# A change to a kernel

A Trainium2 kernel in raw Bass for eight cores. Each change is traced through the code before it is run; then its result is given, and at the end why.

## The inputs

From the reference program:

~~~python
D_MODEL = 1024
BATCH = 4
SEQ = 4096
DEPTH = 2
DEC_BATCH = 32
DEC_SEQ = 32
PAST_LEN = 4096
CHUNK = 64
N_MIXERS = 2
N_ATTN_LAYERS = (DEPTH + 1) // 2
N_GMLP_LAYERS = DEPTH // 2
HEAD_DIM = 64
N_HEADS = D_MODEL // HEAD_DIM
N_KV_HEADS = 4
GQA_GROUP = N_HEADS // N_KV_HEADS
WINDOW = 128
WIN_CHUNKS = WINDOW // CHUNK
QKV_DIM = (N_HEADS + 2 * N_KV_HEADS) * HEAD_DIM
GMLP_CHUNK = 128
GMLP_HALF = 3 * D_MODEL
GMLP_GROUPS = 8
GMLP_GROUP_DIM = GMLP_HALF // GMLP_GROUPS
D_FF = 4 * D_MODEL
PLE_DIM = 256
EPS = 1e-6
NEG_INF = -1e30
kernel_name = 'hybrid_swa_sink_gmlp_stream_step'
def setup_inputs(seed: int = 0) -> dict:
    key = jax.random.key(seed)
    ks = jax.random.split(key, 24)
    f32 = jnp.float32
    nrm = lambda k, shape, scale: jax.random.normal(k, shape, f32) * scale
    win_rows = min(WINDOW, PAST_LEN)
    return {
        'x_prompt': nrm(ks[0], (BATCH, SEQ, D_MODEL), 1.0),
        'x_sample': nrm(ks[1], (DEC_BATCH, DEC_SEQ, D_MODEL), 1.0),
        'p_prompt': nrm(ks[2], (DEPTH, BATCH, SEQ, PLE_DIM), 1.0),
        'p_sample': nrm(ks[3], (DEPTH, DEC_BATCH, DEC_SEQ, PLE_DIM), 1.0),
        'cache_k': nrm(ks[4], (N_ATTN_LAYERS, DEC_BATCH, win_rows, N_KV_HEADS, HEAD_DIM), 1.0),
        'cache_v': nrm(ks[5], (N_ATTN_LAYERS, DEC_BATCH, win_rows, N_KV_HEADS, HEAD_DIM), 1.0),
        'g_mix': 1.0 + nrm(ks[6], (DEPTH, D_MODEL), 0.05),
        'g_ffn': 1.0 + nrm(ks[7], (DEPTH, D_MODEL), 0.05),
        'g_ple': 1.0 + nrm(ks[8], (DEPTH, D_MODEL), 0.05),
        'attn_w_qkv': nrm(ks[9], (N_ATTN_LAYERS, D_MODEL, QKV_DIM), D_MODEL ** -0.5),
        'attn_q_norm': 1.0 + nrm(ks[10], (N_ATTN_LAYERS, HEAD_DIM), 0.05),
        'attn_k_norm': 1.0 + nrm(ks[11], (N_ATTN_LAYERS, HEAD_DIM), 0.05),
        'attn_sinks': nrm(ks[12], (N_ATTN_LAYERS, N_HEADS), 1.0),
        'attn_w_o': nrm(ks[13], (N_ATTN_LAYERS, N_HEADS * HEAD_DIM, D_MODEL), (N_HEADS * HEAD_DIM) ** -0.5),
        'gmlp_w_uv': nrm(ks[14], (N_GMLP_LAYERS, D_MODEL, 2 * GMLP_HALF), D_MODEL ** -0.5),
        'gmlp_v_norm': 1.0 + nrm(ks[15], (N_GMLP_LAYERS, GMLP_HALF), 0.05),
        'gmlp_w_s': nrm(ks[16], (N_GMLP_LAYERS, GMLP_GROUPS, GMLP_CHUNK, GMLP_CHUNK), 0.5 * GMLP_CHUNK ** -0.5),
        'gmlp_b_s': 1.0 + nrm(ks[17], (N_GMLP_LAYERS, GMLP_GROUPS, GMLP_CHUNK), 0.02),
        'gmlp_w_out': nrm(ks[18], (N_GMLP_LAYERS, GMLP_HALF, D_MODEL), GMLP_HALF ** -0.5),
        'ffn_w1': nrm(ks[19], (DEPTH, D_MODEL, D_FF), D_MODEL ** -0.5),
        'ffn_w2': nrm(ks[20], (DEPTH, D_FF, D_MODEL), D_FF ** -0.5),
        'ple_w_proj': nrm(ks[21], (DEPTH, PLE_DIM, D_MODEL), PLE_DIM ** -0.5),
        'ple_w_gate': nrm(ks[22], (DEPTH, D_MODEL, D_MODEL), D_MODEL ** -0.5),
    }
~~~

## The kernel

This version passes the check below. Parts that the changes do not touch are left out, as marked.

~~~python
from contextlib import ExitStack
import numpy as np
import concourse.bass as bass
import concourse.mybir as mybir
from concourse.bass_utils import run_bass_kernel_spmd
F32 = mybir.dt.float32
BF16 = mybir.dt.bfloat16
AF = mybir.ActivationFunctionType
ALU = mybir.AluOpType
AX = mybir.AxisListType
EPS = 1e-6
N_HEADS = 16
SLOPES = [2.0 ** (-8.0 * (h + 1) / N_HEADS) for h in range(N_HEADS)]
NEG = -32768.0
NST = 2
TPS = 8
TP = TPS * 128
TMAX = TP + 128
NTOK = NST * TP + 128
NWB = 6
SLOT = 4096
AW = 73728 // 2
CN_G = 0
CN_QK = 48
CN_QS = 50
CN_SINK = 58
CN_VG = 74
CN_N = 98
GCOL = {"n0": 0, "nh": 0, "gn": 8, "fn0": 16, "fn1": 24, "pn0": 32, "pn1": 40}
def groups_of(st):
    return [(0, 512), (512, 512)] + ([(TP, 128)] if st == NST - 1 else [])
def tiles_of(t0, n):
    return range(t0 // 128, (t0 + n) // 128)
def by_chunk(ph, gi):
    return ph in ("gn", "n0", "nh")
def pooled(ph, gi):
    return ph == "nh" or ph == "n0" and gi != 0
def norm_tail(st, ph, gi, lag=0):
    out = [[] for _ in range(lag)] + [([] if by_chunk(ph, gi) else [("nm", st, ph, gi)]) + [("rs", st, ph, gi)]]
    if not ph.startswith("fn"):
        out += [[("ap", st, ph, gi, c), ("ap", st, ph, gi, c + 1)] for c in range(0, 8, 2)]
    return out
def unslot(slots):
    return [s for slot in slots for s in slot]
def pairwise(x, y):
    n = max(len(x), len(y))
    return [(x[i] if i < len(x) else []) + (y[i] if i < len(y) else []) for i in range(n)]
def merged(*parts):
    live = [[list(p), float(t), 0.0] for p, t in parts]
    out = []
    while live:
        s = min(live, key=lambda x: x[2] / x[1])
        if not s[0]:
            live.remove(s)
            continue
        steps, cost = s[0].pop(0)
        s[2] += cost
        out += steps
    return out
def flat(bundles):
    return [s for steps, _ in bundles for s in steps]
def small(gi):
    return gi in ("h", 2)
def head_job(kind, st, gi, c):
    return (kind, st, gi, c // 4 * 4 if small(gi) else c)
def qkv_bundles(st, gi, n, halo=False):
    out, wait = [], []
    if small(gi):
        jobs = [("kp", st, gi, 0)] + ([] if halo else [("qp", st, gi, 0), ("qp", st, gi, 4)])
        for j in jobs:
            out.append(([j + (0,)] + wait, 2048))
            out.append(([j + (1,)], 2048))
            wait = [("hb",) + j]
            if j[0] == "kp":
                out.append(([("vp", st, gi, 0 if halo else TPS)] + wait, 2048))
                wait = []
        return out + [([], 1024), (wait, 0)]
    lag = 2 if gi == 0 else 1
    for c in [("kp", st, gi, p) for p in range(2)]:
        out.append(([c + (0,), c + (1,)], 8 * n))
        wait.append(("hb",) + c)
    for t in tiles_of(*groups_of(st)[gi]):
        out.append(([("vp", st, gi, t)] + wait[:1], 8 * 256))
        wait = wait[1:]
    for q in [("qp", st, gi, c) for c in range(8)]:
        due = len(wait) - lag + 1
        out.append(([q + (0,)] + wait[:max(due, 0)] + [q + (1,)], 8 * n))
        wait = wait[max(due, 0):] + [("hb",) + q]
    out += [([w], 512) for w in wait]
    return out
def pooled_norm(st, ph, gi):
    out = [[("psq", st, ph, gi, c)] for c in range(2)]
    out += [[("nm", st, ph, gi, c)] + ([("psq", st, ph, gi, c + 2)] if c < 6 else []) for c in range(8)]
    return out + norm_tail(st, ph, gi)
def doubled(slots):
    return [slots[i] + (slots[i + 1] if i + 1 < len(slots) else []) for i in range(0, len(slots), 2)]
def threaded(bundles, slots, first):
    out = []
    for i, (steps, cost) in enumerate(bundles):
        j = i - first
        out.append((steps + (slots[j] if 0 <= j < len(slots) else []), cost))
    return out + [(x, 512) for x in slots[max(0, len(bundles) - first):]]
def attn_bundles(st, tiles):
    units = [(t, g) for t in tiles for g in range(4)]
    out = []
    for i in range(len(units) + 3):
        if i < len(units):
            for half in range(2):
                out.append(([("sc", st) + units[i] + (half,)], 1024))
        if 2 <= i < len(units) + 2:
            out.append(([("pv", st) + units[i - 2]], 1024))
        if i >= 3 and units[i - 3][1] == 3:
            out.append(([("tr", st, units[i - 3][0])], 1024))
    return out
def sample_bundles(st):
    out = []
    for g in range(4):
        out += [([("ss", st, g, kt)], 1024) for kt in range(2)]
        if g:
            out.append(([("spv", st, g - 1)], 1300))
    out += [([], 1024), ([("spv", st, 3)], 1300), ([], 1024), ([("tr", st, TPS)], 1024)]
    return out
def wo_bundles(st, gi, n, wait=()):
    out = []
    for dc in range(8):
        out.append(([("wo", st, gi, dc, 0)], 4 * max(n, 128)))
        steps = [("wo", st, gi, dc, 1), ("cp", st, "fn0", gi, dc), ("sq", st, "fn0", gi, dc)]
        if dc == 1:
            steps += wait
        out.append((steps, 4 * max(n, 128)))
    return out, unslot(norm_tail(st, "fn0", gi))
def blocks8(kind, st, tag, ph, ng):
    seq = [(dc, gi) for dc in range(6) for gi in range(ng)] + [(dc, gi) for gi in range(ng) for dc in (6, 7)]
    out, wait = [], []
    for dc, gi in seq:
        out.append((kind, st) + tag + (dc, gi))
        out += wait
        if kind == "wx":
            out.append(("cp", st, ph, gi, dc))
        out.append(("sq", st, ph, gi, dc))
        wait = unslot(norm_tail(st, ph, gi)) if dc == 7 and gi == 0 else []
    return out, [norm_tail(st, ph, gi, gi if ng == 3 else 1) for gi in range(1, ng)]
def ffn_steps(st, l, wait):
    ng = len(groups_of(st))
    out = []
    for f in range(32):
        for gi in range(ng):
            out.append(("w1", st, l, f, gi))
            out += wait.pop(0) if wait else []
    more, tails = blocks8("w2", st, (l,), "pn%d" % l, ng)
    return out + more, tails
def ple_bundles(st, l, gi, n, wait):
    out = []
    for dc in range(8):
        steps = [("pg", st, l, gi, dc)]
        steps += wait.pop(0) if wait else []
        if l == 0 and dc >= 1:
            steps.append(("sq", st, "gn", gi, dc - 1))
        if l == 0 and dc >= 2:
            steps.append(("nm", st, "gn", gi, dc - 2))
        if dc == 7:
            steps += unslot(wait)
        out.append((steps, 10 * max(n, 128)))
    if l == 1:
        return out, []
    tail = norm_tail(st, "gn", gi)
    return out, [[("sq", st, "gn", gi, 7)], [("nm", st, "gn", gi, 6)], [("nm", st, "gn", gi, 7)] + tail[0]] + tail[1:]
def gate_bundles(st, l, tails):
    grp = groups_of(st)
    out, wait = [], tails[0]
    late = []
    if len(tails) > 1:
        wait, late = pairwise(wait, tails[1][:3]), tails[1][3:]
    for gi in range(len(grp)):
        bundles, wait = ple_bundles(st, l, gi, grp[gi][1], pairwise(wait, late) if gi == 1 else wait)
        out += [list(steps) for steps, _ in bundles]
    return out, wait
def gmlp_steps(st, wait):
    grp = groups_of(st)
    ng = len(grp)
    out = []
    for gi in range(ng):
        for j in range(2):
            for t in tiles_of(*grp[gi]):
                out.append(("vv", st, gi, j, t))
                out += wait.pop(0) if wait else []
    order = [2, 0, 1] if ng == 3 else [0, 1]
    for j in range(2, 8):
        for gi in order:
            out += [("vv", st, gi, j, t) for t in tiles_of(*grp[gi])]
            if j == 7 and gi == 2:
                out.append(("rv", st, gi))
    out += [("rv", st, gi) for gi in range(2)]
    queue = []
    for g in range(8):
        for j in range(3):
            for gi in range(ng):
                out.append(("uu", st, g, j, gi))
                queue.append(("sp", st, g, j, gi))
                if len(queue) > 6:
                    out.append(queue.pop(0))
    out += queue
    more, tails = blocks8("wx", st, (), "fn1", ng)
    return out + more, unslot_pairs(tails)
def unslot_pairs(tails):
    wait = []
    for t in tails:
        wait = pairwise(wait, t)
    return wait
def stage_order(st):
    last = st == NST - 1
    grp = groups_of(st)
    ng = len(grp)
    out = [("begin", st)]
    if st == 0:
        out.append(("clear", 0))
        for c in range(8):
            out += [("sq", 0, "n0", 0, c), ("nm", 0, "n0", 0, c)]
        out += unslot(norm_tail(0, "n0", 0))
        out += flat(threaded(qkv_bundles(0, 0, 512), doubled(pooled_norm(0, "nh", "h")), 9))
        out += flat(qkv_bundles(0, "h", 128, halo=True))
        rest = [(slot, 1600) for slot in pooled_norm(0, "n0", 1)]
    else:
        qkv = threaded(qkv_bundles(st, 0, 512), doubled(pooled_norm(st, "n0", 2)), 0)
        out += flat(threaded(qkv, pooled_norm(st, "n0", 1), 4))
        rest = []
    rest += qkv_bundles(st, 1, 512)
    out += merged((attn_bundles(st, range(0, 4)), 58000), (rest, 74000 if st else 92000))
    wo, wait = wo_bundles(st, 0, 512)
    if last:
        wo = qkv_bundles(st, 2, 128) + wo
    out += merged((attn_bundles(st, range(4, 8)), 58000), (wo, 45000 if last else 33000))
    wo, wait = wo_bundles(st, 1, 512, wait)
    if not last:
        out.append(("halo", st))
        out += flat(wo)
    else:
        out += merged((sample_bundles(st), 18000), (wo, 33000))
        wo, wait = wo_bundles(st, 2, 128, wait)
        out += flat(wo)
    steps, tails = ffn_steps(st, 0, [[], wait])
    out += steps
    gates, wait = gate_bundles(st, 0, tails)
    out += unslot(gates)
    steps, wait = gmlp_steps(st, wait)
    out += steps
    steps, tails = ffn_steps(st, 1, wait)
    out += steps
    gates, _ = gate_bundles(st, 1, tails)
    if not last:
        gates[1].append(("clear", 1))
        for c in range(8):
            gates[3 + c].append(("sq", 1, "n0", 0, c))
            gates[5 + c].append(("nm", 1, "n0", 0, c))
        for i, slot in enumerate(norm_tail(1, "n0", 0)):
            gates[(12, 13, 14, 14, 15)[i]] += slot
    return out + unslot(gates)
ORDER = [s for st in range(NST) for s in stage_order(st)]
class Count:
    def __init__(self):
        self.n = 0
        self.at = {}
    def mark(self, key):
        self.n += 1
        self.at[key] = self.n
    def __getitem__(self, key):
        return self.at[key]
WBLOCKS = []
for _st in range(NST):
    WBLOCKS += [("wkv", _st), ("wq0", _st), ("wq1", _st), ("wo0", _st), ("wo1", _st)]
    for _l in range(2):
        if _l == 1:
            WBLOCKS += [("v%d" % j, _st) for j in range(8)]
            WBLOCKS += [("u%d" % j, _st) for j in range(8)]
            WBLOCKS += [("x%d" % j, _st) for j in range(8)]
        WBLOCKS += [("a%d%d" % (_l, j), _st) for j in range(8)]
        WBLOCKS += [("b%d%d" % (_l, j), _st) for j in range(8)]
        WBLOCKS += [("p%d" % _l, _st), ("g%d0" % _l, _st), ("g%d1" % _l, _st)]
WIDX = {b: i for i, b in enumerate(WBLOCKS)}
def weights_of(s):
    k, st = s[0], s[1]
    if k in ("kp", "vp"):
        return ["wkv"]
    if k == "qp":
# ... lines 285 to 287 left out
    if k == "w1":
        return ["a%d%d" % (s[2], s[3] // 4)]
    if k == "w2":
        return ["b%d%d" % (s[2], s[3])]
    if k == "pg":
        return ["p%d" % s[2], "g%d%d" % (s[2], s[4] // 4)]
    if k == "vv":
        return ["v%d" % s[3]]
    if k == "uu":
# ... lines 297 to 300 left out
BANK = {}
FULL = {}
STAT = Count()
SQ = Count()
RING = {}
RINGREL = {}
PSQ = Count()
PRING = {}
SU = Count()
ACCREL = {}
RS = Count()
AP = Count()
NA = Count()
RH = Count()
AD = Count()
ADREL = {}
HID = Count()
H = Count()
PU = {}
PUREL = {}
PR = Count()
US = Count()
SSQ = Count()
RVD = Count()
RVA = Count()
GN = Count()
VG = Count()
WLAST = {}
def tabulate():
# ... lines 330 to 332 left out
    def take(key, banks, name=None):
        name = name or tuple(banks)
        i = ring.get(name, 0)
        ring[name] = i + 1
        b = banks[i % len(banks)]
        used[b] += 1
        BANK[key] = (b, used[b])
        if key[0] not in ("rs", "hb"):
            filled[b] += 1
            FULL[key] = filled[b]
# ... lines 343 to 347 left out
    for s in ORDER:
        k, st = s[0], s[1]
        if k == "begin":
            pool = [0, 1, 2]
        elif k == "sq":
# ... lines 353 to 365 left out
            if s[4] == 7 and region[1] and not by_chunk(*s[2:4]):
                user[region] = s
        elif k == "psq":
            PSQ.mark(s)
            PRING[PSQ.n] = ("nm",) + s[1:]
        elif k == "cp":
            NA.mark(s)
        elif k == "nm":
            bank = 5 if s[2] == "nh" else 3 if s[2] == "fn0" else 3 + s[3]
            if s[:4] == ("nm", 0, "n0", 1):
                bank = 2
            if len(s) == 4 or s[4] == 0:
# ... lines 378 to 384 left out
        elif k in ("kp", "qp"):
# ... lines 386 to 393 left out
        elif k == "hb":
# ... lines 395 to 397 left out
            AD.mark(s)
            ADREL[AD.n] = ("job", s[1:])
        elif k == "vp":
            take(s, [0, 1, 2, 6, 7] if s[2] == 0 else [0, 1] if s[2] == 2 else pool)
        elif k == "sc":
# ... lines 403 to 407 left out
        elif k in ("pv", "spv"):
            take(s, [6, 7])
        elif k == "tr":
            take(s, [6, 7])
        elif k == "ss":
            take(s, [4, 5, 2])
            if s[3]:
                PU[s] = (s[2], 0)
                PUREL[s] = holder.get(PU[s])
            else:
                PUREL[s] = ("spv", st, s[2] - 2) if s[2] >= 2 else None
        elif k == "wo":
            if s[4] == 0:
                take(s[:4], [0, 1])
        elif k == "w1":
            pool = [0, 1, 2, 6, 7]
            take(s, pool)
            AD.mark(s)
            HID.mark(s)
            ADREL[AD.n] = ("hid", s)
        elif k == "w2":
            take(s, pool)
            H.mark(s)
            user[s[4], False] = s
        elif k == "pg":
            take(s + ("p",), pool)
            take(s + ("g",), pool)
            AD.mark(s)
            H.mark(s)
            ADREL[AD.n] = ("h", s)
        elif k == "vv":
            take(s, pool)
            SSQ.mark(s)
        elif k == "rv":
            for t in tiles_of(*groups_of(st)[s[2]]):
                RVD.mark((st, t))
                if t == TPS:
                    for j in range(8):
                        VG.mark(j)
                GN.mark((st, t))
            RVA.mark(s + ("ln",))
            RVA.mark(s + ("exp",))
        elif k == "uu":
            take(s, pool)
            US.mark(s)
        elif k == "sp":
            take(s, pool)
            PR.mark(s)
        elif k == "wx":
            take(s, pool)
        job = {"pg": s + ("g",)}.get(k, s[:4] if k in ("kp", "qp", "wo") else s)
        for name in weights_of(s):
            WLAST[name, st] = job
tabulate()
UKEY = {n: s[1:] for s, n in US.at.items()}
def build_program():
    nc = bass.Bass("TRN2", target_bir_lowering=False)
    def din(name, shape):
        return nc.dram_tensor(name, list(shape), F32, kind="ExternalInput").ap()
    def dout(name, shape):
        return nc.dram_tensor(name, list(shape), F32, kind="ExternalOutput").ap()
    xT = din("xT", [128, 8, NTOK])
    xhT = din("xhT", [128, 8, 128])
    pTd = din("pTd", [2, 128, 2, NTOK])
    ckz = din("ckz", [128, 4, 4, 128])
    cvv = din("cvv", [128, 4, 4, 64])
    ck = din("ck", [4, 128, 256])
    cv = din("cv", [4, 128, 256])
# ... lines 476 to 499 left out
    def sem(name):
        return es.enter_context(nc.semaphore(name))
    def sb(name, shape, dt):
        return es.enter_context(nc.sbuf_tensor(name, list(shape), dt))
# ... lines 504 to 529 left out
    pb = [es.enter_context(nc.psum_tensor(f"pb{i}", [128, 512], F32)) for i in range(8)]
# ... lines 531 to 549 left out
    hTh = carve(46720, [8, 128], F32)
    kcz = carve(46720, [4, 4 * 128], BF16)
    nTh = carve(50816, [8, 128], BF16)
    vca = carve(50816, [4, 4, 65], BF16)
    stg = [carve(54912 + 1024 * i, [256], F32) for i in range(2)]
    wsf = carve(57344, [2, 8, 128], F32)
# ... lines 556 to 559 left out
    SLB = 9 * 384 * 2
# ... lines 561 to 576 left out
    hids = sem("hidden")
    hs = sem("h_added")
    rcsem = sem("softmax_rc")
    ssqs = sem("v_squares")
    rvd = sem("v_sum")
    rva = sem("v_rstd")
# ... lines 583 to 593 left out
    kvi = sem("kv_cleared")
# ... lines 595 to 604 left out
    kcl = sem("cache_loaded")
# ... lines 606 to 608 left out
    N_INI = 9
    def span_all(st):
        return TP + (128 if st == NST - 1 else 0)
    P_LOADS = {(0, 0): 16, (0, 1): 32, (1, 0): 48, (1, 1): 64}
    def xcount(st, gi):
        return 16 * (st + 1) if gi < 2 else 16
    def wslot(name, st):
        i = WIDX[name, st]
        return i % NWB, 16 * (i // NWB + 1)
    def wview(name, st, a, b):
        return wring[WIDX[name, st] % NWB][:, 0:a * b].rearrange("p (c f) -> p c f", c=a)
    def hview(s, c):
        _, st, ph, gi = s[:4]
        t0, n = (0, 128) if gi == "h" else groups_of(st)[gi]
        if ph == "nh":
            return hTh[:, c, :]
        if ph == "n0" and st == 1 and gi == 0:
            return xp[:, c, :]
        return hT[:, c, t0:t0 + n]
    def rsview(ph, gi, t0, n):
        return rs_t[:, TP:TP + 128] if ph == "nh" else rs_t[:, t0:t0 + n]
    def accview(st, ph, gi):
        if ph.startswith("pn"):
            return adr[gi][:] if gi < 2 else acc2
        t0, n = (TP, 128) if gi == "h" else groups_of(st)[gi]
        return rs_t[:, t0:t0 + n]
    def span(st, gi):
        return (0, 128) if gi == "h" else groups_of(st)[gi]
    def kjob(st, t, g):
        if t < 0:
            return head_job("kp", 0, "h", g // 2)
        return head_job("kp", st, gi_of(st, t), g // 2)
    def vjob(st, t):
        if t < 0:
            return ("vp", 0, "h", 0)
        return ("vp", st, next(i for i, x in enumerate(groups_of(st)) if t in tiles_of(*x)), t)
    def head_cols(job):
        kind, st, gi, _ = job
        return (256 if kind == "kp" else 512) if small(gi) else span(st, gi)[1]
    def gi_of(st, t):
        return next(i for i, x in enumerate(groups_of(st)) if t in tiles_of(*x))
    def kv_of(st, t, g):
        if t < 0:
            return khal[:, g, :], vhal[:, g, :]
        return kz[:, g, t * 128:(t + 1) * 128], va[:, t, g, :]
    def pe_program():
        pe = nc.tensor
        seen = set()
        def first(key):
            new = key not in seen
            seen.add(key)
            return new
        def weights(name, st, a, b):
            if first((name, st)):
                slot, value = wslot(name, st)
                pe.wait_ge(wl[slot], value)
            return wview(name, st, a, b)
        def bank(job):
            b, n = BANK[job]
            if n > 1:
                pe.wait_ge(ev[b], n - 1)
            return pb[b], full[b]
        def evicted(job):
            if first(("evicted", job)):
                b, n = BANK[job]
                pe.wait_ge(ev[b], n)
        def normed(st, ph, gi, c):
            if first(("ap", st, ph, gi, c)):
                pe.wait_ge(aps, AP["ap", st, ph, gi, c])
        def copied(st, ph, gi, c):
            if first(("cp", st, ph, gi, c)):
                pe.wait_ge(nas, NA["cp", st, ph, gi, c])
        pe.wait_ge(inis, N_INI)
        for s in ORDER:
# ... lines 683 to 738 left out
            elif k == "sc":
# ... lines 740 to 743 left out
                if first(("kv", st)):
                    pe.wait_ge(kvi, 2 + 3 * st)
                if t == 0 and st == 1 and first("halo"):
                    pe.wait_ge(halos, 2)
# ... lines 748 to 773 left out
            elif k == "ss":
                _, _, g, kt = s
                t = TPS
                if first("cache"):
                    pe.wait_ge(kcl, 80)
                out, done = bank(s)
                c0 = g // 2 * 4
# ... lines 781 to 881 left out
            elif k == "sp":
# ... lines 883 to 887 left out
                for i, t in enumerate(tiles_of(t0, n)):
                    if first(("gn", st, t)):
                        pe.wait_ge(gns, GN[st, t])
                    ins = pe.matmul(out[:, i * 128:(i + 1) * 128], gvn[g][:, t, j * 128:(j + 1) * 128], WtT[:, 1 if t == TPS else 0, g, :], start=True, stop=True)
                ins.then_inc(done, 1)
            elif k == "wx":
                _, _, dc, gi = s
                t0, n = span(st, gi)
                w = weights("x%d" % dc, st, 24, 128)
                out, done = bank(s)
# ... lines 898 to 903 left out
    def act_program():
        act = nc.scalar
        def square(key, src, n):
            i = RING[key]
            if i > 3:
                user = RINGREL[i - 3]
                if user[0] == "sq":
                    act.wait_ge(sus, SU[user])
                else:
                    act.wait_ge(stat, STAT[user])
            act.activation(sqr[(i - 1) % 3][:, 0:n], src, AF.Square).then_inc(sqs, 1)
        def ad_slot(key):
            i = AD[key]
            if i > 3:
                how, of = ADREL[i - 3]
                if how == "job":
                    b, n = BANK[of]
                    act.wait_ge(ev[b], n)
                elif how == "hid":
                    act.wait_ge(hids, HID[of])
                else:
                    act.wait_ge(hs, H[of])
            return adr[(i - 1) % 3]
        act.wait_ge(cnl, 16)
        act.activation(esink[:], cnt[:, CN_SINK:CN_SINK + 16], AF.Exp).then_inc(esk, 1)
        act.wait_ge(inis, N_INI)
        for s in ORDER:
            k, st = s[0], s[1]
            if k == "sq":
                _, _, ph, gi, c = s
                t0, n = span(st, gi)
                if ph == "n0" and st == 1:
                    act.wait_ge(xpl[c], 16)
                elif ph == "n0":
                    act.wait_ge(xl[gi][c], xcount(st, gi))
                elif ph == "fn0":
# ... lines 940 to 944 left out
                elif ph == "gn":
                    act.wait_ge(hs, H["pg", st, 0, gi, c])
                else:
                    act.wait_ge(hs, H["w2", st, int(ph[2]), c, gi])
                if c == 0 and not by_chunk(ph, gi):
                    if ph == "fn1" and st == NST - 1:
                        act.wait_ge(gst, 128)
                    if ph.startswith("pn"):
                        act.wait_ge(hids, HID["w1", st, int(ph[2]), 31, len(groups_of(st)) - 1])
                    user = ACCREL[s]
                    if user and user[0] == "ap":
                        act.wait_ge(aps, AP[user])
                    elif user and user[0] == "w2":
                        act.wait_ge(hs, H[user])
                    elif user:
                        act.wait_ge(sus, SU[user])
# ... lines 961 to 963 left out
            elif k == "cp":
                _, _, ph, gi, c = s
                t0, n = span(st, gi)
                b, use = BANK[("wo", st, gi, c) if ph == "fn0" else ("wx", st, c, gi)]
                act.wait_ge(ev[b], use)
                g = GCOL[ph] + c
                act.activation(nT[:, c, t0:t0 + n], hT[:, c, t0:t0 + n], AF.Copy, scale=cnt[:, g:g + 1]).then_inc(nas, 1)
            elif k == "rs":
                _, _, ph, gi = s
                t0, n = span(st, gi)
                r = rsview(ph, gi, t0, n)
                b, use = BANK[s]
# ... lines 976 to 985 left out
            elif k == "hb":
# ... lines 987 to 992 left out
                act.activation(r[:, 0:n], r[:, 0:n], AF.Exp, scale=-0.5).then_inc(rhs_, 1)
            elif k == "vp":
                _, _, gi, t = s
                b, use = BANK[s]
                act.wait_ge(full[b], FULL[s])
                if gi != "h" and st == NST - 1 and t >= TPS - 1:
                    act.activation(stg[t - TPS + 1], pb[b][:, 0:256], AF.Copy).then_inc(nvst, 1)
                o = vhal[:, :, 0:64] if gi == "h" else va[:, t, :, 0:64]
                act.activation(o, pb[b][:, 0:256].rearrange("p (g d) -> p g d", g=4), AF.Copy).then_inc(ev[b], 1)
# ... lines 1002 to 1014 left out
                        o = pz[s[2] % 2].rearrange("p (b x) -> p b x", b=4)[:, :, i * 128:i * 128 + 32]
                        x = x.rearrange("p (b q) -> p b q", b=4)
                    else:
                        slot, half = PU[s]
                        o = Pu[slot][:, half, i * n:(i + 1) * n]
                    ins = act.activation(o, x, AF.Exp, scale=float(SLOPES[h]))
                ins.then_inc(ev[b], 1)
            elif k == "w1":
                n = span(st, s[4])[1]
                b, use = BANK[s]
                r = ad_slot(s)
                act.wait_ge(full[b], FULL[s])
                act.activation(r[:, 0:n], pb[b][:, 0:n], AF.Relu).then_inc(ev[b], 1)
            elif k == "pg":
                n = span(st, s[3])[1]
                b, _ = BANK[s + ("g",)]
                r = ad_slot(s)
                if s[3] == 0 and s[4] < 3 and (AD[s] - 1) % 3 < 2:
                    act.wait_ge(sus, SU["sq", st, "pn%d" % s[2], (AD[s] - 1) % 3, 7])
                act.wait_ge(full[b], FULL[s + ("g",)])
                act.activation(r[:, 0:n], pb[b][:, 0:n], AF.Sigmoid).then_inc(ev[b], 1)
            elif k == "vv":
                _, _, gi, j, t = s
                b, use = BANK[s]
                act.wait_ge(full[b], FULL[s])
                act.activation(gvn[j][:, t, :], pb[b][:, 0:384], AF.Gelu_apprx_tanh).then_inc(ev[b], 1)
            elif k == "rv":
                tl = tiles_of(*span(st, s[2]))
                v = rsv_t[:, tl[0]:tl[-1] + 1]
                act.wait_ge(rvd, RVD[st, tl[-1]])
                act.activation(v, v, AF.Ln, bias=epsb[:], scale=1.0 / 3072).then_inc(rva, 1)
                act.wait_ge(rva, RVA[s + ("ln",)])
                act.activation(v, v, AF.Exp, scale=-0.5).then_inc(rva, 1)
            elif k == "uu":
                n = span(st, s[4])[1]
                b, use = BANK[s]
                i = US[s]
                if i > 8:
                    act.wait_ge(prs, PR[("sp",) + UKEY[i - 8]])
                act.wait_ge(full[b], FULL[s])
                act.activation(uring[(i - 1) % 8][:, 0:n], pb[b][:, 0:n], AF.Gelu_apprx_tanh).then_inc(ev[b], 1)
    def dve_program():
        dve = nc.vector
        nrc = 0
        dve.memset(ones_d[:], 1.0 / 1024).then_inc(inis, 1)
        dve.memset(epsb[:], EPS).then_inc(inis, 1)
        dve.memset(blk1[:], 0.0).then_inc(inis, 1)
        dve.wait_ge(inis, 3)
        dve.memset(blk1[0:64, 0:64], 1.0 / 64).then_inc(inis, 1)
        dve.memset(blk1[64:128, 64:128], 1.0 / 64).then_inc(inis, 1)
        dve.memset(khal[:], 0.0).then_inc(inis, 1)
        dve.memset(vhal[:], 1.0).then_inc(inis, 1)
        dve.wait_ge(pinis, 2)
        dve.tensor_copy(identb[:], adr[0][:, 0:128]).then_inc(inis, 1)
        dve.wait_ge(cnl, 16)
        dve.tensor_scalar(gq[:], cnt[:, CN_QS:CN_QS + 8], cnt[:, CN_QK:CN_QK + 1], None, ALU.mult).then_inc(inis, 1)
        dve.wait_ge(inis, N_INI)
        for s in ORDER:
            k, st = s[0], s[1]
            if k == "ap":
                _, _, ph, gi, c = s
                t0, n = span(st, gi)
                dve.wait_ge(rss, RS["rs", st, ph, gi])
                o = nTh[:, c, :] if ph == "nh" else nT[:, c, t0:t0 + n]
                g = GCOL[ph] + c
                dve.scalar_tensor_tensor(o, hview(s, c), cnt[:, g:g + 1], rsview(ph, gi, t0, n), ALU.mult, ALU.mult).then_inc(aps, 1)
            elif k == "hb":
                _, kind, sj, gi, p0 = s
                t0, n = span(sj, gi)
                b, _ = BANK[s[1:]]
                r = adr[(AD[s] - 1) % 3]
                if kind == "kp" and p0 == 0 and gi == 0:
                    dve.wait_ge(kvi, 2 + 3 * sj)
                dve.wait_ge(rhs_, RH[s])
                for i in range(head_cols(s[1:]) // n):
# ... lines 1090 to 1092 left out
                    if kind == "qp":
                        ins = dve.scalar_tensor_tensor(qT[:, p, t0:t0 + n], x, gq[:, p:p + 1], ri, ALU.mult, ALU.mult)
                        continue
                    if sj == NST - 1 and gi in (1, 2):
                        which, off = (1, 0) if gi == 2 else (0, n - 128)
                        dve.scalar_tensor_tensor(kf32[:, which, p, :], x[:, off:off + 128], cnt[:, CN_QK + 1:CN_QK + 2], ri[:, off:off + 128], ALU.mult, ALU.mult).then_inc(kfs, 1)
# ... lines 1099 to 1104 left out
            elif k in ("pv", "spv"):
# ... lines 1106 to 1118 left out
                nrc += 1
            elif k == "tr":
                t = s[2]
                b, use = BANK[s]
                dve.wait_ge(full[b], FULL[s])
                dve.tensor_copy(qT[:, :, t * 128:(t + 1) * 128], pb[b][:].bitcast(BF16).rearrange("p (c q) -> p c q", c=8)).then_inc(ev[b], 1)
            elif k == "halo":
                dve.wait_ge(ev[BANK[kjob(st, TPS - 1, 2)][0]], BANK[kjob(st, TPS - 1, 2)][1])
                dve.tensor_copy(khal[:], kz[:, :, TP - 128:TP]).then_inc(halos, 1)
                dve.tensor_copy(vhal[:], va[:, TPS - 1, :, :]).then_inc(halos, 1)
                dve.wait_ge(wsl, 48)
                for i in range(2):
                    dve.tensor_tensor(WtT[:, i, :, :], wsf[:, i, :, :], trl.unsqueeze(1).to_broadcast([128, 8, 128]), ALU.mult).then_inc(setup2, 1)
            elif k == "wx" or k == "wo" and s[4]:
                gi, dc = (s[2], s[3]) if k == "wo" else (s[3], s[2])
                t0, n = span(st, gi)
                job = s[:4]
                b, use = BANK[job]
                dve.wait_ge(full[b], FULL[job])
                dve.tensor_tensor(hT[:, dc, t0:t0 + n], pb[b][:, 0:n], hT[:, dc, t0:t0 + n], ALU.add).then_inc(ev[b], 1)
            elif k == "w1":
                _, _, l, f, gi = s
                t0, n = span(st, gi)
                b, use = BANK[s]
                r = adr[(AD[s] - 1) % 3]
                if st == NST - 1 and l == 0 and f == 0:
                    dve.wait_ge(outs, 80)
                if st == NST - 1 and l == 1 and f == 0:
                    dve.wait_ge(gst, 128)
                if f == 0 and l == 0 and st == 0:
                    dve.wait_ge(setup2, 2)
                dve.wait_ge(ev[b], use)
                dve.tensor_tensor(hid[:, f, t0:t0 + n], r[:, 0:n], r[:, 0:n], ALU.mult).then_inc(hids, 1)
            elif k == "w2":
                _, _, l, dc, gi = s
                t0, n = span(st, gi)
                b, use = BANK[s]
                dve.wait_ge(rss, RS["rs", st, "fn%d" % l, gi])
                dve.wait_ge(full[b], FULL[s])
                if H[s] > 1:
                    dve.wait_ge(hs, H[s] - 1)
                dve.tensor_tensor(tp[:, 0:n], pb[b][:, 0:n], rs_t[:, t0:t0 + n], ALU.mult).then_inc(ev[b], 1)
                dve.wait_ge(ev[b], use)
                dve.tensor_tensor(hT[:, dc, t0:t0 + n], tp[:, 0:n], hT[:, dc, t0:t0 + n], ALU.add).then_inc(hs, 1)
            elif k == "pg":
                _, _, l, gi, dc = s
                t0, n = span(st, gi)
                b, use = BANK[s + ("p",)]
                bg, useg = BANK[s + ("g",)]
                r = adr[(AD[s] - 1) % 3]
                dve.wait_ge(ev[bg], useg)
                dve.tensor_tensor(r[:, 0:n], pb[b][:, 0:n], r[:, 0:n], ALU.mult).then_inc(ev[b], 1)
                dve.wait_ge(ev[b], use)
                dve.tensor_tensor(hT[:, dc, t0:t0 + n], hT[:, dc, t0:t0 + n], r[:, 0:n], ALU.add).then_inc(hs, 1)
            elif k == "vv":
                _, _, gi, j, t = s
                b, use = BANK[s]
                if SSQ[s] > 2:
                    dve.wait_ge(ssqs, SSQ[s] - 2)
                dve.wait_ge(ev[b], use)
                x = gvn[j][:, t, :]
                dve.scalar_tensor_tensor(tph[SSQ[s] % 2][:, 0:384], x, 1.0, x, ALU.mult, ALU.mult, accum_out=ssq_t[:, t * 8 + j:t * 8 + j + 1]).then_inc(ssqs, 1)
            elif k == "rv":
                tl = tiles_of(*span(st, s[2]))
                gi = s[2]
                for t in tl:
                    dve.wait_ge(ssqs, SSQ["vv", st, gi, 7, t])
                    dve.reduce_sum(rsv_t[:, t:t + 1], ssq_t[:, t * 8:(t + 1) * 8], axis=AX.X).then_inc(rvd, 1)
                dve.wait_ge(rva, RVA[s + ("exp",)])
                for t in tl:
                    if t == TPS:
                        dve.wait_ge(vgl, 128)
                        for j in range(8):
                            dve.scalar_tensor_tensor(vgr[j], gvn[j][:, t, :], rsv_t[:, t:t + 1], vgr[j], ALU.mult, ALU.mult).then_inc(vgs, 1)
                        dve.wait_ge(vgs, 8)
                    v = gvall[:, :, t * 384:(t + 1) * 384]
                    dve.tensor_scalar(v, v, rsv_t[:, t:t + 1], None, ALU.mult).then_inc(gns, 1)
            elif k == "sp":
                _, _, g, j, gi = s
                t0, n = span(st, gi)
                cc = 3 * g + j
                b, use = BANK[s]
                if PR[s] > 2:
                    dve.wait_ge(prs, PR[s] - 2)
                dve.wait_ge(full[b], FULL[s])
                sg = tph[PR[s] % 2]
                i = 32 if gi == 2 else 128
                x = pb[b][:, 0:n].rearrange("p (t i) -> p t i", i=i)
                bias = bbc[:, g * 128:g * 128 + i].unsqueeze(1).to_broadcast([128, n // i, i])
                dve.scalar_tensor_tensor(sg[:, 0:n].rearrange("p (t i) -> p t i", i=i), x, cnt[:, CN_VG + cc:CN_VG + cc + 1], bias, ALU.mult, ALU.add).then_inc(ev[b], 1)
                dve.wait_ge(ev[b], use)
                ub, un = BANK[("uu",) + s[1:]]
                dve.wait_ge(ev[ub], un)
                u = uring[(US[("uu",) + s[1:]] - 1) % 8]
                dve.tensor_tensor(prd[g][:, j, t0:t0 + n], u[:, 0:n], sg[:, 0:n], ALU.mult).then_inc(prs, 1)
    def pool_program():
        pool = nc.gpsimd
        pool.memset(adr[0][:, 0:128], 0.0).then_inc(pinis, 1)
        pool.wait_ge(pinis, 1)
        pool.affine_select(out=adr[0][:, 0:128], in_=adr[0][:, 0:128], pattern=[[-1, 128]], compare_op=ALU.not_equal, fill=1.0, base=0, channel_multiplier=1).then_inc(pinis, 1)
        source = {"wkv": w_kv, "wq0": w_q[0], "wq1": w_q[1], "wo0": w_o[0], "wo1": w_o[1]}
        for j in range(8):
            source.update({"v%d" % j: w_v[j], "u%d" % j: w_u[j], "x%d" % j: w_x[j]})
            for l in range(2):
                source.update({"a%d%d" % (l, j): w_1[l, j], "b%d%d" % (l, j): w_2[l, j]})
        for l in range(2):
            source.update({"p%d" % l: w_p[l], "g%d0" % l: w_g[l, 0], "g%d1" % l: w_g[l, 1]})
        def load_p(st, l):
            n = span_all(st)
            pool.dma_start(out=pT[:, :, 0:n], in_=pTd[l, :, :, st * TP:st * TP + n]).then_inc(pl, 16)
        def load_block(i):
            name, st = WBLOCKS[i]
            src = source[name]
            if i >= NWB:
                gone = WBLOCKS[i - NWB]
                b, _ = BANK[WLAST[gone]]
                pool.wait_ge(full[b], FULL[WLAST[gone]])
                if gone == ("g01", 0):
                    load_p(0, 1)
                elif gone == ("g11", 0):
                    load_p(1, 0)
                    pool.dma_start(out=kcz, in_=ckz.rearrange("p b g k -> p b (g k)")).then_inc(kcl, 16)
                    pool.wait_ge(kvi, 5)
                    for b4 in range(4):
                        pool.dma_start(out=vca[:, b4, :, 0:64], in_=cvv[:, b4, :, :]).then_inc(kcl, 16)
                elif gone == ("g01", 1):
                    load_p(1, 1)
            a, f = src.shape[1], src.shape[2]
            if i == 0:
                for c in range(2):
                    pool.wait_ge(xl[0][c], 16)
            pool.dma_start(out=wview(name, st, a, f), in_=src).then_inc(wl[i % NWB], 16)
        for i in range(3):
            load_block(i)
        pool.dma_start(out=bias4[:], in_=cbias).then_inc(bl, 16)
        after = {("psq", 0, "n0", 1, 7): [3, 4, 5]}
        for i in range(NWB, len(WBLOCKS)):
            job = WLAST[WBLOCKS[i - NWB]]
            after.setdefault(job[:-1] if job[0] == "pg" else job, []).append(i)
        for s in ORDER:
            if s[0] == "clear":
                st = s[1]
                if st:
                    for gi in range(2):
                        b, _ = BANK["w2", st - 1, 1, 7, gi]
                        pool.wait_ge(full[b], FULL["w2", st - 1, 1, 7, gi])
                pool.memset(kz, 0.0).then_inc(kvi, 1)
                pool.memset(va[:, :, :, 64:65], 1.0).then_inc(kvi, 1)
                if st == NST - 1:
                    pool.memset(vca[:, :, :, 64:65], 1.0).then_inc(kvi, 1)
            elif s == ("vp", NST - 1, 0, 3):
                pool.wait_ge(aps, AP["ap", NST - 1, "n0", 0, 7])
                for i in range(2):
                    pool.memset(pz[i], 0.0).then_inc(pzs, 1)
            elif s[0] == "psq":
                _, st, ph, gi, c = s
                n = span(st, gi)[1]
                i = PSQ[s]
                if i > 2:
                    pool.wait_ge(stat, STAT[PRING[i - 2]])
                if ph == "nh":
                    pool.wait_ge(hhl, 16)
                else:
                    pool.wait_ge(xl[gi][c], xcount(st, gi))
                pool.tensor_tensor(tph[(i - 1) % 2][:, 0:n], hview(s, c), hview(s, c), ALU.mult).then_inc(psqs, 1)
            if s[0] == "sq" and s[4] > 0 and not by_chunk(*s[2:4]):
                _, st, ph, gi, c = s
                n = span(st, gi)[1]
                x = sqr[(RING[s] - 1) % 3][:, 0:n]
                pool.wait_ge(sqs, SQ[s])
                if c > 1:
                    pool.wait_ge(sus, SU["sq", st, ph, gi, c - 1])
                pool.tensor_tensor(x if c == 7 else accview(st, ph, gi), accview(st, ph, gi), x, ALU.add).then_inc(sus, 1)
            job = s[:4] if s[0] in ("qp", "wo") and s[4] else s
            for i in after.pop(job, []):
                load_block(i)
                if i == NWB - 1:
                    load_p(0, 0)
        assert not after
    def sp_program():
        sp = nc.sync
        def load_x(st, gi, c):
            t0, n = groups_of(1)[gi]
            sp.dma_start(out=hT[:, c, t0:t0 + n], in_=xT[:, c, st * TP + t0:st * TP + t0 + n]).then_inc(xl[gi][c], 16)
        sp.dma_start(out=cnt[:], in_=cn).then_inc(cnl, 16)
# ... lines 1304 to 1319 left out
        for s in ORDER:
            k, st = s[0], s[1]
            if k == "vp" and s[2] != "h" and st == NST - 1 and s[3] >= TPS - 1:
                i = s[3] - TPS + 1
                sp.wait_ge(nvst, i + 1)
                sp.dma_start(out=nvs1 if i else nvp, in_=stg[i]).then_inc(outs, 16)
            elif k == "hb" and s[1:] == ("kp", NST - 1, 2, 0):
                sp.wait_ge(kfs, 4)
                sp.dma_start(out=nkT, in_=kf32).then_inc(outs, 16)
            elif k == "rv" and s[2] == 2:
                for j in range(8):
                    sp.wait_ge(vgs, j + 1)
                    sp.dma_start(out=gvs[:, j * 384:(j + 1) * 384], in_=vgr[j]).then_inc(gst, 16)
            elif k == "vv" and s == ("vv", NST - 1, 0, 2, 0):
                sp.wait_ge(aps, AP["ap", st, "gn", 2, 7])
                for j in range(8):
                    sp.dma_start(out=vgr[j], in_=vgd[j * 384:(j + 1) * 384].partition_broadcast(128)).then_inc(vgl, 16)
            elif k == "w2" and s == ("w2", 0, 1, 7, 1):
                sp.wait_ge(hs, H[s])
                for c in range(8):
                    sp.dma_start(out=xp[:, c, :], in_=xT[:, c, TP:TP + 512]).then_inc(xpl[c], 16)
            elif k == "pg" and s[2] == 1:
                _, _, _, gi, dc = s
                t0, n = span(st, gi)
                sp.wait_ge(hs, H[s])
                sp.dma_start(out=yT[:, dc, st * TP + t0:st * TP + t0 + n], in_=hT[:, dc, t0:t0 + n]).then_inc(ys[gi][dc] if gi < 2 else ys2, 16)
                if st == 0 and dc >= 2:
# ... lines 1347 to 1349 left out
        for gi in range(2):
# ... lines 1351 to 1377 left out
_PROG = {}
def make_in_maps(inp, n_cores):
# ... lines 1380 to 1382 left out
    xp = f(inp["x_prompt"]); xs_ = f(inp["x_sample"]); pp = f(inp["p_prompt"]); ps_ = f(inp["p_sample"])
    ckk = f(inp["cache_k"])[0]; cvv = f(inp["cache_v"])[0]
    def kblocks(w, cols):
        k, n = w.shape
        return np.ascontiguousarray(w.reshape(k // 128, 128, n // cols, cols).transpose(2, 1, 0, 3))
# ... lines 1388 to 1390 left out
    w_uv = f(inp["gmlp_w_uv"])[0]
    w1 = f(inp["ffn_w1"]); w2 = f(inp["ffn_w2"]); wg = f(inp["ple_w_gate"]); wp = f(inp["ple_w_proj"])
    w_s = f(inp["gmlp_w_s"])[0]
    wsT = np.zeros((2, 128, 8, 128), np.float32)
# ... lines 1395 to 1398 left out
    qk = np.stack([np.tile(f(inp["attn_q_norm"])[0], 2), np.tile(f(inp["attn_k_norm"])[0], 2)], 1)
    shared = dict(
        vgd=f(inp["gmlp_v_norm"])[0], wsT=wsT, bsd=f(inp["gmlp_b_s"])[0].reshape(-1),
        w_q=kblocks(wq, 512), w_kv=kblocks(w_qkv[:, 1024:], 512)[0], w_o=kblocks(f(inp["attn_w_o"])[0], 512),
        w_1=np.stack([kblocks(w1[l], 512) for l in range(2)]), w_2=np.stack([kblocks(w2[l], 128) for l in range(2)]),
        w_p=np.stack([kblocks(wp[l], 1024)[0] for l in range(2)]), w_g=np.stack([kblocks(wg[l], 512) for l in range(2)]),
        w_v=kblocks(w_uv[:, 3072:], 384), w_u=kblocks(w_uv[:, :3072], 384), w_x=kblocks(f(inp["gmlp_w_out"])[0], 128),
# ... lines 1406 to 1408 left out
    for core in range(n_cores):
# ... lines 1410 to 1416 left out
        ckc = ckk[4 * core:4 * core + 4]
        cvc = cvv[4 * core:4 * core + 4]
        z = np.zeros((128, 4, 4, 128), np.float32)
        for g in range(4):
# ... lines 1421 to 1458 left out
def kernel(**inputs):
    n_cores = 8
    if "p" not in _PROG:
        _PROG["p"] = build_program()
    nc = _PROG["p"]
    in_maps = make_in_maps(inputs, n_cores)
    res = run_bass_kernel_spmd(nc, in_maps, core_ids=list(range(n_cores)))
    return assemble(res.results, n_cores)
~~~

## The check

Each version is built for the chip and then run in the instruction-level simulator with its race detector on. The run must end, and the outputs must be finite and agree with the reference within bounds. A version can fail by a data race, a semaphore race, a deadlock, NaN or inf, wrong values, a read of memory that it has not written, or a refusal by the build. The simulator fills memory that was never written with NaN and refuses most reads of bytes that still belong to an earlier tile. The race detector takes semaphore waits and drains, with what follows from them, as order. Queue order serves between TensorE's matmuls and transposes, except in the row-tile case below; on another engine it does not order a compute instruction's write after an earlier compute instruction's read, whatever the distance. It also counts as data races, when nothing orders them, two engines on one PSUM bank and 32-partition quadrant, reads included; two matmuls from different row tiles of one tiling mode into one bank and quadrant; and two Pool instructions in which different Q7 cores both read or both write the same 16 partitions, the cores being counted from each operand's start partition. A wait on an engine's compute instruction covers its earlier compute instructions. Most reads of SBUF or PSUM bytes last written under another tensor's name are refused, padding included.

## Change 1, to the kernel above

~~~diff
--- before.py
+++ after.py
@@ -175,6 +175,8 @@
         bundles, wait = ple_bundles(st, l, gi, grp[gi][1], pairwise(wait, late) if gi == 1 else wait)
         out += [list(steps) for steps, _ in bundles]
     return out, wait
+def rv_tiles(s):
+    return [TPS] if s[2] == 2 else list(range(TPS))
 def gmlp_steps(st, wait):
     grp = groups_of(st)
     ng = len(grp)
@@ -190,12 +192,13 @@
             out += [("vv", st, gi, j, t) for t in tiles_of(*grp[gi])]
             if j == 7 and gi == 2:
                 out.append(("rv", st, gi))
-    out += [("rv", st, gi) for gi in range(2)]
     queue = []
     for g in range(8):
         for j in range(3):
             for gi in range(ng):
                 out.append(("uu", st, g, j, gi))
+                if (g, j, gi) == (0, 0, 1):
+                    out.append(("rv", st, 0))
                 queue.append(("sp", st, g, j, gi))
                 if len(queue) > 6:
                     out.append(queue.pop(0))
@@ -222,7 +225,7 @@
         rest = [(slot, 1600) for slot in pooled_norm(0, "n0", 1)]
     else:
         qkv = threaded(qkv_bundles(st, 0, 512), doubled(pooled_norm(st, "n0", 2)), 0)
-        out += flat(threaded(qkv, pooled_norm(st, "n0", 1), 4))
+        out += flat(threaded(qkv, pooled_norm(st, "n0", 1), 2))
         rest = []
     rest += qkv_bundles(st, 1, 512)
     out += merged((attn_bundles(st, range(0, 4)), 58000), (rest, 74000 if st else 92000))
@@ -439,7 +442,7 @@
             take(s, pool)
             SSQ.mark(s)
         elif k == "rv":
-            for t in tiles_of(*groups_of(st)[s[2]]):
+            for t in rv_tiles(s):
                 RVD.mark((st, t))
                 if t == TPS:
                     for j in range(8):
@@ -1039,7 +1042,7 @@
                 act.wait_ge(full[b], FULL[s])
                 act.activation(gvn[j][:, t, :], pb[b][:, 0:384], AF.Gelu_apprx_tanh).then_inc(ev[b], 1)
             elif k == "rv":
-                tl = tiles_of(*span(st, s[2]))
+                tl = rv_tiles(s)
                 v = rsv_t[:, tl[0]:tl[-1] + 1]
                 act.wait_ge(rvd, RVD[st, tl[-1]])
                 act.activation(v, v, AF.Ln, bias=epsb[:], scale=1.0 / 3072).then_inc(rva, 1)
@@ -1179,10 +1182,9 @@
                 x = gvn[j][:, t, :]
                 dve.scalar_tensor_tensor(tph[SSQ[s] % 2][:, 0:384], x, 1.0, x, ALU.mult, ALU.mult, accum_out=ssq_t[:, t * 8 + j:t * 8 + j + 1]).then_inc(ssqs, 1)
             elif k == "rv":
-                tl = tiles_of(*span(st, s[2]))
-                gi = s[2]
+                tl = rv_tiles(s)
                 for t in tl:
-                    dve.wait_ge(ssqs, SSQ["vv", st, gi, 7, t])
+                    dve.wait_ge(ssqs, SSQ["vv", st, gi_of(st, t), 7, t])
                     dve.reduce_sum(rsv_t[:, t:t + 1], ssq_t[:, t * 8:(t + 1) * 8], axis=AX.X).then_inc(rvd, 1)
                 dve.wait_ge(rva, RVA[s + ("exp",)])
                 for t in tl:
@@ -1235,12 +1237,6 @@
                 pool.wait_ge(full[b], FULL[WLAST[gone]])
                 if gone == ("g01", 0):
                     load_p(0, 1)
-                elif gone == ("g11", 0):
-                    load_p(1, 0)
-                    pool.dma_start(out=kcz, in_=ckz.rearrange("p b g k -> p b (g k)")).then_inc(kcl, 16)
-                    pool.wait_ge(kvi, 5)
-                    for b4 in range(4):
-                        pool.dma_start(out=vca[:, b4, :, 0:64], in_=cvv[:, b4, :, :]).then_inc(kcl, 16)
                 elif gone == ("g01", 1):
                     load_p(1, 1)
             a, f = src.shape[1], src.shape[2]
@@ -1254,7 +1250,10 @@
         after = {("psq", 0, "n0", 1, 7): [3, 4, 5]}
         for i in range(NWB, len(WBLOCKS)):
             job = WLAST[WBLOCKS[i - NWB]]
-            after.setdefault(job[:-1] if job[0] == "pg" else job, []).append(i)
+            job = job[:-1] if job[0] == "pg" else job
+            if WBLOCKS[i] in (("wo0", 1), ("wo1", 1), ("a00", 1)):
+                job = ("psq", 1, "n0", 1, 7)
+            after.setdefault(job, []).append(i)
         for s in ORDER:
             if s[0] == "clear":
                 st = s[1]
@@ -1266,7 +1265,13 @@
                 pool.memset(va[:, :, :, 64:65], 1.0).then_inc(kvi, 1)
                 if st == NST - 1:
                     pool.memset(vca[:, :, :, 64:65], 1.0).then_inc(kvi, 1)
-            elif s == ("vp", NST - 1, 0, 3):
+            elif s == ("tr", NST - 1, 0):
+                load_p(1, 0)
+                pool.wait_ge(hs, H["w2", 0, 1, 7, 1])
+                pool.dma_start(out=kcz, in_=ckz.rearrange("p b g k -> p b (g k)")).then_inc(kcl, 16)
+                pool.wait_ge(kvi, 5)
+                for b4 in range(4):
+                    pool.dma_start(out=vca[:, b4, :, 0:64], in_=cvv[:, b4, :, :]).then_inc(kcl, 16)
                 pool.wait_ge(aps, AP["ap", NST - 1, "n0", 0, 7])
                 for i in range(2):
                     pool.memset(pz[i], 0.0).then_inc(pzs, 1)
~~~

### Trace

1. Hunks in order.
 - `rv_tiles` is new: `[8]` for gi 2, else `0..7`.
 - `gmlp_steps`: the two steps `("rv", st, 0)` and `("rv", st, 1)` become one `("rv", st, 0)`, placed after `("uu", st, 0, 0, 1)`. Touches rsv_t, ssq_t, rvd, rva, gns.
 - `stage_order`, stage 1: `pooled_norm(st, "n0", 1)` is threaded from bundle 2 instead of 4. Touches the order of psq and nm steps, the two-slot tph ring, and semaphores psqs and stat.
 - `tabulate`, ACT and DVE `rv`: tile lists come from `rv_tiles`.
 - `load_block`: the `("g11", 0)` branch (pT load, kcz, vca) is removed.
 - `after`: blocks wo0, wo1 and a00 of stage 1 are issued at `("psq", 1, "n0", 1, 7)`.
 - `pool_program`: the removed loads and the pz memsets go to `("tr", 1, 0)`; the branch at `("vp", 1, 0, 3)` is gone.

2. The merged `rv`, counts. Stage 0 marks RVD and GN for tiles 0..7; stage 1 marks tile 8 first (after its j = 7 `vv`), then 0..7. DVE walks the same lists: eight reduces, eight rvd increments, a wait on the exp count, then eight gns increments. ACT waits `RVD[st, 7]` and treats columns 0:8 at once. `gi_of(st, t)` gives 0 for t = 0..3 and 1 for t = 4..7, so `SSQ["vv", st, gi, 7, t]` exists for each. No `("rv", st, 1)` key is read in the printed lines. Counts agree.

3. Can the later place of `rv` stall the engines? The first `sp` is emitted when the queue exceeds six, on the seventh `uu`, so `rv` precedes it and the gns waits on PE can be met. ACT runs uu(0,0,0), uu(0,0,1), then `rv`; DVE has no step for `uu`, so it reaches the reduces after its last `vv`. PE's uu matmuls need weights and banks only. Nothing circular is visible here. The placement of uring is in left-out carve lines, so its aliasing cannot be judged.

4. The threading in stage 1, expanded. `pooled_norm` gives slots [psq0], [psq1], then for c = 0..7 [nm c, psq c+2] (psq only for c < 6), then the tail. Write B for gi 2 (doubled, from bundle 0) and A for gi 1 (from bundle 2); P is psq and N is nm. `threaded` appends the B slot first, then the A slot:
 - bundle 0: PB0 PB1
 - bundle 1: NB0 PB2 NB1 PB3
 - bundle 2: NB2 PB4 NB3 PB5, then PA0
 - bundle 3: NB4 PB6 NB5 PB7, then PA1
 - bundle 4: NB6 NB7, then NA0 PA2
 
 Under the old start of 4, PA0 came in bundle 4, behind PB7. Now it sits between PB5 and PB6.

5. Pool's view. Its order is PB0 to PB5, PA0, PB6, PB7, PA1, PA2. The ring is shared: `PSQ.mark(s)` numbers all of them in one sequence, and Pool runs
 `if i > 2: pool.wait_ge(stat, STAT[PRING[i - 2]])`
 with `PRING[PSQ.n] = ("nm",) + s[1:]`. Let PB0 have number m+1. Then PB4 = m+5, PB5 = m+6, PA0 = m+7, PB6 = m+8, PB7 = m+9. The waits are:
 - PA0 waits for NB4.
 - PB6 waits for NB5.
 - PB7 waits for the reader of number m+7, which is NA0.

6. Is PA0's wait for NB4 satisfiable? NB4 needs PB4, which Pool has already issued before PA0. Yes. PB6's wait for NB5 needs PB5, already issued. Yes, so Pool gets as far as PB7.

7. Is PB7's wait satisfiable? `stat` has to reach the count for `("nm", 1, "n0", 1, 0)`. PE follows ORDER, in which NB6 and NB7 come before NA0 (bundle 4). NB7 is the statistics matmul on chunk 7 of gi 2, whose square is made by PB7 itself: `pool.tensor_tensor(tph[(i - 1) % 2][:, 0:n], hview(s, c), hview(s, c), ALU.mult).then_inc(psqs, 1)`. The Trainium skill says TensorE matmuls start and complete in program order, so NA0 cannot overtake NB7. PE's `nm` lines are left out; psqs is the semaphore that PB7 raises, and NB7 has no printed producer for that input other than PB7. So the chain is: PB7 waits for NA0, NA0 stands behind NB7, and NB7 waits for PB7.

8. Could another engine raise `stat` or write the chunk? `pooled("n0", 2)` is true, and stage 1 emits `sq` on n0 only for gi 0, so ACT makes no square for gi 2. STAT is one monotone count and NA0's mark follows NB7's in ORDER. Could PB7 be the other party's slot in a different ring? Both use `tph[(i - 1) % 2]` and m+7, m+9 share a slot, so the wait is a true slot dependency. No release exists.

9. Check that the old order is free of this. With start 4, the B sequence PB0..PB7 is contiguous, PA0 waits for NB6 and PA1 for NB7, both ahead of NA0 on PE. The cycle therefore comes from the change from 4 to 2, and does not depend on timing.

10. Moved weight loads. WBLOCKS places p1, g10, g11 of stage 0 six before wo0, wo1, a00 of stage 1. Each still waits `full` of its gone block's last pg job, and all are behind stage 0. The key `("psq", 1, "n0", 1, 7)` appears once in ORDER, ahead of the first `wo`. Blocks wkv, wq0 and wq1 keep their early places, so kp and qp are not starved by this hunk.

11. Moved cache loads. `load_p(1, 0)` follows a00's wait on `full` of the last stage 0 pg on Pool's queue; P_LOADS (48) keeps its order. kcz occupies bytes 46720 to 50816 of the arena and vca 50816 to 52896, both inside hid. `H["w2", 0, 1, 7, 1]` is the last w2 of stage 0, and DVE waited `full` before it, so hid's readers are done. `kvi` 5 is 2 + 3 from the clears, and kcl still gets 16 × 5 = 80. `("tr", 1, 0)` precedes the first `ss`, and pz keeps its aps wait. This part holds.

12. Weighing. The rv merge, the load moves and the cache move hold in the printed lines. The threading from bundle 2 leaves Pool stuck at the psq of gi 2, chunk 7, and PE stuck at its nm, on every schedule, at the start of stage 1. An unseen link is the PE wait on psqs; without it NB7 would read a tph slot that PB7 has not yet written, a race instead. The forecast is that the run will hang.

Verdict before the run: it deadlocks (chance of passing: 3 in 100).

### Result

The version deadlocked.

~~~text
DeadlockException: Deadlock detected!
simulate(): machine quiescent with 5 timeline(s) still parked — deadlock:
  Core 0: PE waits for PL, PL waits for PE.
  Core 0: PE is stuck at I-14483 (EventSemaphore, just before kernel.py:705): pool_square (Sem118) is 24 and must be >= 25. PL I-638 (TensorTensor, kernel.py:1288) would add 1, but comes 2 instructions after I-636, where PL is stuck; 7 more instructions would add to it.
  Core 0: PL is stuck at I-636 (EventSemaphore, just before kernel.py:1288): stat_mm (Sem116) is 86 and must be >= 88. PE I-14484 (Matmult, kernel.py:705) would add 1, but comes 1 instruction after I-14483, where PE is stuck; 65 more instructions would add to it.
  Core 0: SP is stuck at I-157 (EventSemaphore, just before kernel.py:1330): v_staged (Sem139) is 0 and must be >= 1. ACT I-2788 (Activation, kernel.py:1002) would add 1, but comes 133 instructions after I-2655, where ACT is stuck; 1 more instruction would add to it.
  Core 0: ACT is stuck at I-2655 (EventSemaphore, just before kernel.py:1004): full7 (Sem107) is 103 and must be >= 104. PE I-14496 (Matmult, kernel.py:740) would add 1, but comes 13 instructions after I-14483, where PE is stuck; 138 more instructions would add to it.
  Core 0: DVE is stuck at I-6354 (EventSemaphore, just before kernel.py:1083): rstd_set (Sem120) is 14 and must be >= 15. ACT I-2660 (Activation, kernel.py:982) would add 1, but comes 5 instructions after I-2655, where ACT is stuck; 16 more instructions would add to it.
~~~

## Trying a fix

Steps 5 to 7 found this. PE's stop at pool_square 24 of 25 is NB7 wanting PB7, number 25; PL's at stat_mm 86 of 88 is PB7 wanting NA0, behind NB7. PA0 must follow PB7. Start 3 suffices and still threads earlier than 4.

~~~diff
--- before.py
+++ after.py
@@ -226,5 +226,5 @@
     else:
         qkv = threaded(qkv_bundles(st, 0, 512), doubled(pooled_norm(st, "n0", 2)), 0)
-        out += flat(threaded(qkv, pooled_norm(st, "n0", 1), 2))
+        out += flat(threaded(qkv, pooled_norm(st, "n0", 1), 3))
         rest = []
     rest += qkv_bundles(st, 1, 512)
~~~

With start 3, PB0 to PB7 take numbers 17 to 24 and PA0 takes 25. PA0 waits for NB6, PA1 for NB7 and PA2 for NA0, and each precedes on PE what depends on the waiting square. The counts follow ORDER. Still unproved are the left-out bank lines and the arena placement of uring, which ACT now writes before the merged rv. The moved loads keep their waits, so a pass is likely. Chance of passing: 82 in 100.

The patched version passed the check.

The run confirms that start 3 removes the deadlock and that no second fault was behind it in the check; the patched version was not run on a chip. The patch cures the fault and gives up one of the two bundles by which the threading moved earlier. "PA0 must follow PB7" is too strong: PA0 between PB6 and PB7 would also do, since PB7 would then wait for NB6.

## Why change 1 failed

The deciding rule is in the code: two in-order queues may not each wait for something behind the other's stop. Before the change, all of gi 2's squares preceded gi 1's first on Pool, so each reuse of the ring waited for an `nm` that stands earlier on PE than the one reading the new square. A chip would hang too, since the Trainium skill's page "Debugging Trainium Hangs" names unsatisfiable semaphore waits as a cause.

The trace in hindsight. Steps 4 to 7 decided it, and they hold. Step 7 inferred PE's wait on psqs, since PE's `nm` lines are left out; the message shows that wait, which settles the doubt left in step 12, where a race was the alternative. Step 9's account of the old start recounts correctly. Step 11's placing of kcz and vca inside hid rests on left-out carve lines, and step 3's claim about PE's `uu` matmuls on left-out PE lines. The rv merge and both load moves, which steps 2, 3, 10 and 11 examined, also stand in the patched version, which passed.

To carry over. When two streams that share a small ring are interleaved at a new offset, number the ring's uses across both, and check that each reuse waits for a reader that stands, on the consumer's queue, before the consumers of the square being written and of every later one.
